# A change to a kernel

A Trainium2 kernel in raw Bass. Each change is traced through the code before it is run; then its result is given, and at the end why.

## The inputs

From the reference program:

~~~python
D_MODEL = 1024
BATCH = 1
SEQ = 2048
DEPTH = 1
CHUNK = 64
GM_BLOCK = 128
GM_HEADS = 4
GM_HEAD_DIM = 128
GM_DIM = GM_HEADS * GM_HEAD_DIM
HG_HEADS = 4
HG_DK = 128
HG_DV = 128
HG_FDIM = HG_HEADS * HG_DK
HG_IDIM = HG_HEADS * HG_DV
N_BRANCH = 2
D_FF = 2816
CONV_W = 3
EPS = 1e-6
TINY = 1e-30
LB_MAX = 0.999
IN_SIZES = (GM_DIM, GM_DIM, HG_FDIM, HG_FDIM, HG_IDIM, HG_IDIM, N_BRANCH * D_MODEL)
IN_COLS = 2 * GM_DIM + 2 * HG_FDIM + 2 * HG_IDIM + N_BRANCH * D_MODEL
kernel_name = "hybrid_gmlp_hgrn2_convffn_trunk"
_drawn_inputs = setup_inputs
def setup_inputs(seed: int = 0) -> dict:
    key = jax.random.key(seed)
    ks = jax.random.split(key, 20)
    f32 = jnp.float32
    def nrm(k, shape, scale):
        return jax.random.normal(k, shape, f32) * scale
    return {
        "x": nrm(ks[0], (BATCH, SEQ, D_MODEL), 1.0),
        "mix_norm": 1.0 + nrm(ks[1], (DEPTH, D_MODEL), 0.05),
        "w_in": nrm(ks[2], (DEPTH, D_MODEL, IN_COLS), D_MODEL ** -0.5),
        "gm_ln_g": 1.0 + nrm(ks[3], (DEPTH, GM_DIM), 0.05),
        "gm_ln_b": nrm(ks[4], (DEPTH, GM_DIM), 0.02),
        "gm_ws": nrm(ks[5], (DEPTH, GM_HEADS, GM_BLOCK, GM_BLOCK), GM_BLOCK ** -0.5),
        "gm_bs": 1.0 + nrm(ks[6], (DEPTH, GM_HEADS, GM_BLOCK), 0.1),
        "hg_lb_logits": nrm(ks[7], (DEPTH, HG_FDIM), 0.5),
        "hg_norm_g": 1.0 + nrm(ks[8], (DEPTH, HG_DV), 0.05),
        "w_br_gm": nrm(ks[9], (DEPTH, GM_DIM, D_MODEL), GM_DIM ** -0.5),
        "w_br_hg": nrm(ks[10], (DEPTH, HG_IDIM, D_MODEL), HG_IDIM ** -0.5),
        "w_out": nrm(ks[11], (DEPTH, D_MODEL, D_MODEL), D_MODEL ** -0.5),
        "ffn_norm": 1.0 + nrm(ks[12], (DEPTH, D_MODEL), 0.05),
        "w_up": nrm(ks[13], (DEPTH, D_MODEL, 2 * D_FF), D_MODEL ** -0.5),
        "conv_w": nrm(ks[14], (DEPTH, CONV_W, 2 * D_FF), CONV_W ** -0.5),
        "conv_b": nrm(ks[15], (DEPTH, 2 * D_FF), 0.02),
        "w_down": nrm(ks[16], (DEPTH, D_FF, D_MODEL), D_FF ** -0.5),
        "final_norm": 1.0 + nrm(ks[17], (D_MODEL,), 0.05),
    }
def setup_inputs(seed=0):
    import zlib
    import numpy as np
    out = dict(_drawn_inputs(seed))
    spreads = {}
    factors = {'gm_ln_g': 4.112,
     'gm_ln_b': 8.0,
     'hg_norm_g': 3.474,
     'conv_b': 4.232,
     'gm_bs': 2.955,
     'ffn_norm': 2.711}
    for name, (base, spread) in spreads.items():
        noise = np.random.default_rng([zlib.crc32(name.encode()), seed]).standard_normal(out[name].shape)
        drawn = base * np.exp(spread * noise) if base else spread * noise
        out[name] = __import__('jax').numpy.asarray(drawn.astype(out[name].dtype))
    for name, factor in factors.items():
        out[name] = (out[name] * factor).astype(out[name].dtype)
    return out
~~~

## The kernel

This version passes the check below. Parts that the changes do not touch are left out, as marked.

~~~python
import concourse.bass as bass
from concourse import mybir
F32 = mybir.dt.float32
F32R = mybir.dt.float32r
U32 = mybir.dt.uint32
ACT = mybir.ActivationFunctionType
ALU = mybir.AluOpType
P = 128
D = 1024
SEQ = 2048
TT = 512
NT = SEQ // TT
NC = TT // P
KD = D // P
NH = 4
FF = 2816
KF = FF // P
EPS = 1e-6
TINY = 1e-30
LB_MAX = 0.999
LEVELS = [1, 2, 4, 8, 16, 32, 64]
GM_CHUNK = 64
# ... lines 23 to 28 stand in the diff
UNITS = U_DOWN + 3 * KD
DOWN_SPLIT = [0, 8, 15, KF]
B_FRONT = 1
B_MIX = B_FRONT + 3 * NH
B_OUT = B_MIX + KD
B_UP = B_OUT + KD // 2
B_DOWN = B_UP + KF
B_TILE = B_DOWN + KD // 2 - B_FRONT
C_MIXN, C_FFNN, C_FINN = 0, KD, 2 * KD
# ... lines 38 to 42 left out
N_PAR = C_CB + 2 * KF
class Steps:
    def __init__(self, sem, names, head_start=0):
        self.sem, self.names, self.n, self.head_start = sem, names, 0, head_start
    def did(self, name):
        assert self.names[self.n % len(self.names)] == name, (self.names[self.n % len(self.names)], name)
        self.n += 1
        return self.sem, 1
    def at(self, name, turn):
        return self.sem, turn * len(self.names) + (self.names.index(name) + 1 + self.head_start)
    def before(self, turn):
        return self.sem, turn * len(self.names) + self.head_start
# ... lines 55 to 57 left out
def blocks(ap, s):
    return ap.rearrange("p (n s) -> p n s", s=s)
def spread(ap, s):
    return ap.unsqueeze(2).broadcast_to([P, ap.shape[1], s])
def build(nc, x_t, w_units, par, masks_in, ident_in, gm_wt, ln_b, gm_bs, out):
    top = [nc.sbuf_base + (-nc.sbuf_base) % 64]
    def place(name, shape, dt=F32, at=None):
        size = 4
        for n in shape[1:]:
            size *= n
        if at is None:
            at = top[0]
            top[0] += size + (-size) % 64
            assert top[0] <= nc.sbuf_usable_end, (name, top[0])
        return nc.alloc_sbuf_tensor_at(name, shape, dt, offset=at)
    def room(size):
        at = top[0]
        top[0] += size
        return at
    BLK = TT * 4
    raw = [place(f"raw{i}", [P, KD, P]) for i in range(2)]
    w_hi = [place(f"w_hi{i}", [P, KD, P], F32R) for i in range(2)]
    w_lo = [place(f"w_lo{i}", [P, KD, P], F32R) for i in range(2)]
    h_hi = place("h_hi", [P, KD, TT], F32R)
    at_lo = room(KD * BLK)
    h_lo = place("h_lo", [P, KD, TT], F32R, at_lo)
    x_in = place("x_in", [P, KD, TT], F32, at_lo)
    res = place("res", [P, KD, TT])
    carry = place("carry", [P, NH, P])
    state = place("state", [P, NC, P])
    halo = place("halo", [P, (NT + 1) * 2 * KF, 2])
    params = place("params", [P, N_PAR])
    lower = place("lower", [P, 4, NH])
    masks = place("masks", [P, NC * P + len(LEVELS) * NC * P // 2], U32)
    ident = place("ident", [P, P])
    ones = place("ones", [P, P])
    eps = place("eps", [P, 1])
    scratch = place("scratch", [P, 8])
    gm_w = place("gm_w", [P, NH, P])
    gm_b = place("gm_b", [P, NH, P])
# ... lines 98 to 103 stand in the diff
    a_hi = place("a_hi", [P, NH, TT], F32R, arena)
    a_lo = place("a_lo", [P, NH, TT], F32R, arena + 4 * BLK)
    b_hi = place("b_hi", [P, NH, TT], F32R, arena + 8 * BLK)
    b_lo = place("b_lo", [P, NH, TT], F32R, arena + 12 * BLK)
    y_at = arena + 16 * BLK
    y_hi = place("y_hi", [P, KD, TT], F32R, y_at)
    y_lo = place("y_lo", [P, KD, TT], F32R, y_at + KD * BLK)
# ... lines 111 to 123 left out
    v_tok = place("v_tok", [P, NC, NH * P], F32, y_at + 20 * BLK)
    late = y_at + 24 * BLK
    og_act = place("og_act", [P, TT], F32, late)
    i_tok = place("i_tok", [P, TT], F32, late + BLK)
    k_tok = place("k_tok", [P, TT], F32, late + 2 * BLK)
    scores = place("scores", [P, TT], F32, late + 3 * BLK)
    assert late + 4 * BLK <= arena + 2 * KF * BLK
    SLOT = BLK + 64
    pool = room(10 * SLOT)
    def temp(name, slot, width=TT):
        return place(name, [P, width], F32, pool + slot * SLOT)
# ... lines 135 to 161 stand in the diff
    head_dve = Steps(sem("head_dve"), ["k"] + names + ["m1", "m0", "m64", "m32", "m16", "m8", "m4", "m2", "st0", "st1",
                                                       "st2", "st3", "st4", "inv", "unit", "b", "b_hi", "b_lo"])
    gm_dve = Steps(sem("gm_dve"), [f"bn{c}" for c in range(NC)] + [f"ag{c}" for c in range(NC)] + ["inv"]
                   + [f"vn{c}" for c in range(NC)]
                   + [f"{n}{h}" for h in range(NH) for n in ("mix", "a", "a_hi", "a_lo")])
    gm_act = Steps(sem("gm_act"), ["std"])
    gm_pe = Steps(sem("gm_pe"), [f"mix{h}" for h in range(NH)])
    mix_dve = Steps(sem("mix_dve"), [f"{n}{j}" for j in range(2) for n in ("b", "a", "y", "y_hi", "y_lo")], 1)
# ... lines 170 to 180 stand in the diff
            names += ([f"f{c + 1}"] if c + 1 < a + 4 else []) + [f"lo{c}"]
# ... lines 182 to 190 stand in the diff
        return params[:, bass.ds(c + i, 1)]
    mask_of, at = {0: masks[:, 0:TT]}, TT
    for s in LEVELS:
        mask_of[s] = masks[:, at:at + TT // 2]
# ... lines 195 to 202 left out
    def _(sp):
        def load(unit, slot):
            sp.dma_start(raw[slot][:, :, :], w_units[unit]).then_inc(raw_in[slot], 16)
        def stream(t, first, last):
            with sp.Fori(0, (last - first) // 2) as i:
# ... lines 208 to 236 stand in the diff
                po.tensor_tensor(w_lo[j][:, :, :], raw[j][:, :, :], w_hi[j][:, :, :].bitcast(F32),
                                 ALU.subtract).then_inc(lo_made, 1)
    @block.scalar
    def _(act):
        def weights_hi(t, u, i=0):
            slot = u % 2
            act.wait_ge(unit_done, t * UNITS + i + (u + 1))
# ... lines 244 to 271 stand in the diff
                u = h * 6
                weights_hi(t, 0, u)
                act.activation(sig_f[:, :], bank[0][:, :], ACT.Sigmoid).then_inc(*head_act.did("sig_f"))
                act.activation(sig_nf[:, :], bank[0][:, :], ACT.Sigmoid, scale=-1.0).then_inc(evac[0], 1)
# ... lines 276 to 282 left out
                act.activation(i_tok[:, :], bank[2][:, :], ACT.Copy).then_inc(*head_act.did("i_tok"))
                weights_hi(t, 4, u)
                act.activation(v_act[:, :], bank[0][:, :], ACT.Gelu).then_inc(evac[0], 1)
                act.wait_ge(*head_pe.at("k_tok", it))
# ... lines 287 to 313 stand in the diff
                    act.wait_ge(evac[j], t * B_TILE + p + (B_OUT + 1))
                    act.wait_ge(*res_dve.before(t * (2 * KD) + p * 2 + j))
                    act.activation(sq_r[:, :], res[:, p * 2 + j, :],
                                   ACT.Square).then_inc(*res_act.did("sq"))
            norm_rms(t * 2 + 1)
            norm_hi(t * 2 + 1, 0, KD)
            with act.Fori(0, KF) as f:
                it = t * KF + f
# ... lines 322 to 330 left out
            for p in range(KD // 2):
                for j in range(2):
                    for part in range(3):
                        weights_hi(t, U_DOWN + 6 * p + 3 * j + part)
                        if p == 1 and part < 2:
                            for c in range(4 * j + 2 * part, 4 * j + 2 * part + 2):
                                pre_square(t + 1, c)
                        if p == 2 and j == 0 and part == 0:
                            norm_rms(t * 2 + 2)
                        if p >= 2 and j == 0 and part < 2:
                            norm_hi(t * 2 + 2, 4 * (p - 2) + 2 * part, 4 * (p - 2) + 2 * part + 2)
                    c = 2 * p + j
# ... lines 343 to 364 stand in the diff
                    whole(c + 1)
                dve.wait_ge(*norm_act.at(f"hi{c}", turn))
                dve.tensor_tensor(h_lo[:, c, :], h_f32[c % 2][:, :], h_hi[:, c, :].bitcast(F32),
# ... lines 368 to 380 stand in the diff
        dve.reciprocal(lower[:, 2, :], lower[:, 1, :]).then_inc(pro_dve, 1)
        dve.wait_ge(pro_dve, 3)
        dve.tensor_tensor(lower[:, 3, :], lower[:, 1, :], lower[:, 2, :], ALU.mult).then_inc(pro_dve, 1)
        dve.wait_ge(pro_dve, 4)
        dve.tensor_tensor(lower[:, 1, :], lower[:, 3, :], lower[:, 3, :], ALU.subtract).then_inc(pro_dve, 1)
        dve.wait_ge(pro_dve, 5)
# ... lines 387 to 402 stand in the diff
                it = t * NH + h
                used = t * B_TILE + h * 3 + B_FRONT
                keep = lower[:, 3, bass.ds(h, 1)]
                def then(name):
# ... lines 407 to 458 left out
                dve.tensor_tensor(o_unit[:, :], o_rms[:, :], bank[4][:, :], ALU.mult).then_inc(*head_dve.did("unit"))
# ... lines 460 to 463 left out
                dve.tensor_scalar(b_hi[:, h, :], b_f32[:, :], 1.0, None, ALU.mult).then_inc(*head_dve.did("b_hi"))
# ... lines 465 to 467 left out
            dve.wait_ge(*head_act.at("v_tok", t * NH + (NH - 1)))
            for c in range(NC):
                dve.bn_stats(out=stats[:, c, :], in_=v_tok[:, c, :]).then_inc(*gm_dve.did(f"bn{c}"))
            dve.wait_ge(*gm_dve.at(f"bn{NC - 1}", t))
# ... lines 472 to 477 stand in the diff
            for c in range(NC):
                dve.tensor_scalar(v_tok[:, c, :], v_tok[:, c, :], moments[:, c, 0:1], spreads[:, 1, c:c + 1],
                                  ALU.subtract, ALU.mult).then_inc(*gm_dve.did(f"vn{c}"))
            for h in range(NH):
# ... lines 482 to 486 left out
                dve.wait_ge(*gm_dve.at(f"mix{h}", t))
                dve.tensor_tensor(a_f32[:, :], gm_mix[:, :], u_act[:, h, :], ALU.mult).then_inc(*gm_dve.did(f"a{h}"))
                dve.wait_ge(*gm_dve.at(f"a{h}", t))
                dve.tensor_copy(a_hi[:, h, :], a_f32[:, :]).then_inc(*gm_dve.did(f"a_hi{h}"))
# ... lines 491 to 515 stand in the diff
                dve.wait_ge(*zero_dve.at("sum_out", t))
                dve.wait_ge(res_in, t * 16 + 16)
                for j in range(2):
                    dve.wait_ge(unit_done, t * UNITS + p * 2 + (U_OUT + j + 1))
# ... lines 520 to 522 left out
                    dve.tensor_tensor(sum_r[:, :], sum_r[:, :], sq_r[:, :], ALU.add).then_inc(*res_dve.did("sum"))
# ... lines 524 to 548 left out
            dve.memset(sum_r[:, :], 0.0).then_inc(*zero_dve.did("sum_down"))
            dve.memset(sum_n[:, :], 0.0).then_inc(*zero_dve.did("sum_n"))
            dve.wait_ge(*zero_dve.at("sum_n", t))
            for p in range(KD // 2):
                if p == 2:
                    norm_inv(t * 2 + 2)
                if p >= 2:
                    norm_parts(t * 2 + 2, x_in, C_MIXN, 4 * (p - 2), 4 * (p - 1))
                for j in range(2):
                    if p == 1:
                        for c in range(4 * j, 4 * j + 4):
                            pre_sum(t + 1, c)
                    c = 2 * p + j
                    dve.wait_ge(unit_done, t * UNITS + (U_DOWN + 3 * c + 3))
# ... lines 563 to 574 stand in the diff
            slot = u % 2
            if ready is None:
                pe.wait_ge(hi_made, t * UNITS + i + (u + 1))
                for k in range(n):
                    pe.matmul(dst, w_hi[slot][:, off + k, :], rhs_hi(k), start=first and k == 0, stop=False)
                    pe.matmul(dst, w_hi[slot][:, off + k, :], rhs_lo(k), start=False, stop=False)
                pe.wait_ge(lo_made, t * UNITS + i + (u + 1))
                for k in range(n):
                    mm = pe.matmul(dst, w_lo[slot][:, off + k, :], rhs_hi(k), start=False, stop=last and k == n - 1)
# ... lines 584 to 601 stand in the diff
            return mm
        def level(s):
            dst = level_out(s)
            for c in range(NC):
# ... lines 606 to 626 stand in the diff
                pe.wait_ge(evac[0], used + 2)
                flip(bank[2], i_raw).then_inc(*head_pe.did("i_tok"))
                pe.wait_ge(*head_dve.at("qr1", it))
                level(1).then_inc(*head_pe.did("s1"))
                for c in range(NC):
                    cols = slice(c * P, (c + 1) * P)
                    mm = pe.matmul(bank[4][:, cols], kp[1][:, cols], q0[:, cols], start=True, stop=True)
# ... lines 634 to 638 left out
                for a, b in ((64, 32), (16, 8), (4, 2)):
                    level(a)
                    level(b).then_inc(*head_pe.did(f"s{a}_{b}"))
# ... lines 642 to 648 stand in the diff
                    mm = pe.matmul(bank[2][:, cols], k_tok[:, cols], i_tok[:, cols], start=True, stop=True)
                mm.then_inc(*head_pe.did("update"))
                for c in range(NC):
                    cols = slice(c * P, (c + 1) * P)
                    pe.matmul(bank[4][:, cols], i_tok[:, cols], scores[:, cols], start=True, stop=False)
# ... lines 654 to 699 stand in the diff
            def down(c, i, ready=None):
                j = c % 2
                for part in range(3):
                    a, b = DOWN_SPLIT[part], DOWN_SPLIT[part + 1]
                    if part == 2 and ready:
                        pe.wait_ge(*ready)
                    products(t, U_DOWN + 3 * c + part, i, bank[j][:, :], lambda k: g_hi[:, a + k, :],
                             lambda k: g_lo[:, a + k, :], b - a, first=part == 0, last=part == 2)
            pe.wait_ge(*up_dve.at("g_lo", t * KF + (KF - 2)))
            for c in range(4):
# ... lines 710 to 722 stand in the diff
    import numpy as np
    return np.asarray(a).reshape(-1, P).T
def _units(inputs):
    import numpy as np
    def unit(w, col, k0=0, k1=None):
        a = np.asarray(w)[k0 * P:None if k1 is None else k1 * P, col * P:(col + 1) * P]
        return a.reshape(-1, P, P).transpose(1, 0, 2)
    w_in, w_up, w_down = inputs["w_in"][0], inputs["w_up"][0], inputs["w_down"][0]
    u_at, v_at, q_at, f_at, i_at, og_at = (NH * n for n in range(6))
    ga_at, gb_at = 6 * NH, 6 * NH + KD
    out = np.zeros((UNITS + 2, P, KD, P), np.float32)
    n = 0
    for h in range(NH):
# ... lines 736 to 749 stand in the diff
    for f in range(KF):
        out[n], out[n + 1] = unit(w_up, f), unit(w_up, KF + f)
        n += 2
# ... lines 753 to 770 left out
    inputs = {k: np.asarray(v) for k, v in inputs.items()}
    x_t = np.zeros((NT + 1, P, KD, TT), np.float32)
    x_t[:NT] = inputs["x"][0].reshape(NT, TT, KD, P).transpose(0, 3, 2, 1)
    par = np.zeros((P, N_PAR), np.float32)
    for at, a in ((C_MIXN, inputs["mix_norm"][0]), (C_FFNN, inputs["ffn_norm"][0]), (C_FINN, inputs["final_norm"]),
                  (C_LB, inputs["hg_lb_logits"][0]), (C_LNG, inputs["gm_ln_g"][0]), (C_HGN, inputs["hg_norm_g"][0]),
                  (C_CW, inputs["conv_w"][0]), (C_CB, inputs["conv_b"][0])):
# ... lines 778 to 797 left out
~~~

## The check

Each version is built for the chip and then run in the instruction-level simulator with its race detector on. The run must end, and the outputs must be finite and agree with the reference within bounds. A version can fail by a data race, a semaphore race, a deadlock, NaN or inf, wrong values, a read of memory that it has not written, or a refusal by the build. The simulator fills memory that was never written with NaN and refuses most reads of bytes that still belong to an earlier tile. The race detector takes semaphore waits and drains, with what follows from them, as order. Queue order serves between TensorE's matmuls and transposes, except in the row-tile case below; on another engine it does not order a compute instruction's write after an earlier compute instruction's read, whatever the distance. It also counts as data races, when nothing orders them, two engines on one PSUM bank and 32-partition quadrant, reads included; two matmuls from different row tiles of one tiling mode into one bank and quadrant; and two Pool instructions in which different Q7 cores both read or both write the same 16 partitions, the cores being counted from each operand's start partition. A wait on an engine's compute instruction covers its earlier compute instructions. Most reads of SBUF or PSUM bytes last written under another tensor's name are refused, padding included.

## Change 1, to the kernel above

~~~diff
--- before.py
+++ after.py
@@ -23,6 +23,8 @@
 GM_BANKS = (2, 3, 5, 7)
 U_FRONT = 0
 U_MIX = U_FRONT + 6 * NH
+G_UNIT = [0, 4, 10, 16]
+B_UNIT = [8, 14, 20, 22]
 U_OUT = U_MIX + 3 * KD
 U_UP = U_OUT + KD
 U_DOWN = U_UP + 2 * KF
@@ -98,6 +100,9 @@
     stats = place("stats", [P, NC, 6])
     moments = place("moments", [P, NC, 2])
     spreads = place("spreads", [P, 2, NC])
+    tok_n = place("tok_n", [P, 2, NC])
+    tok_r = place("tok_r", [P, 2, NC])
+    sum_r = place("sum_r", [P, TT])
     arena = room(2 * KF * BLK)
     g_hi = place("g_hi", [P, KF, TT], F32R, arena)
     g_lo = place("g_lo", [P, KF, TT], F32R, arena + KF * BLK)
@@ -135,27 +140,31 @@
     sig_f, sig_nf, sig_q, sig_og = (temp(n, i) for i, n in enumerate(("sig_f", "sig_nf", "sig_q", "sig_og")))
     i_raw, v_act, o_sq, o_rms = temp("i_raw", 4), temp("v_act", 5), temp("o_sq", 6), temp("o_rms", 7)
     o_unit, b_f32 = temp("o_unit", 8), temp("b_f32", 9)
-    sq_n, sum_n, rms_n, inv_n = temp("sq_n", 0), temp("sum_n", 1), temp("rms_n", 2), temp("inv_n", 3)
+    sum_n, diag_n = temp("sum_n", 1), temp("diag_n", 3)
     h_f32 = [temp("h_f32a", 4), temp("h_f32b", 5)]
-    sq_r, rms_r, inv_r, sum_r = temp("sq_r", 6), temp("rms_r", 7), temp("inv_r", 8), temp("sum_r", 9)
+    sq_r, diag_r = temp("sq_r", 6), temp("diag_r", 7)
     conv = [temp("conv0", 0), temp("conv1", 1)]
     silu, g_f32 = temp("silu", 2), temp("g_f32", 3)
     z = [temp("z0", 4, TT + 2), temp("z1", 5, TT + 2)]
-    gate_a, gate_b = [temp("ga0", 0), temp("ga1", 1)], [temp("gb0", 2), temp("gb1", 3)]
+    gate_a = [[temp("ga00", 0), temp("ga01", 1)], [place(f"ga1{j}", [P, TT], F32, late + j * BLK) for j in range(2)]]
+    gate_b = [[temp("gb00", 2), temp("gb01", 3)],
+              [place(f"gb1{j}", [P, TT], F32, late + (2 + j) * BLK) for j in range(2)]]
     gm_mix, a_f32 = temp("gm_mix", 8), temp("a_f32", 9)
     br_b, br_a, y_f32 = temp("br_b", 4), temp("br_a", 5), temp("y_f32", 6)
-    lnb_row, bs_row = temp("lnb_row", 0), temp("bs_row", 1)
+    lnb_row, bs_row = temp("lnb_row", 0), temp("bs_row", 2)
     bank = [nc.alloc_psum_tensor(f"bank{i}", [P, TT], F32) for i in range(8)]
     def sem(name):
         return nc.alloc_semaphore(name)
-    consts_in, x_next_in, res_in, out_sent = sem("consts_in"), sem("x_next_in"), sem("res_in"), sem("out_sent")
+    par_in, consts_in, res_in, out_sent = sem("par_in"), sem("consts_in"), sem("res_in"), sem("out_sent")
+    ident_here = sem("ident_here")
+    x_next_in = [sem("x_next_in0"), sem("x_next_in1")]
     raw_in = [sem("raw_in0"), sem("raw_in1")]
     hi_made, lo_made, unit_done = sem("hi_made"), sem("lo_made"), sem("unit_done")
     evac = [sem("evac0"), sem("evac1")]
-    N_CONST = 16 * 6
-    head_act = Steps(sem("head_act"), ["sig_f", "sig_q", "sig_og", "i_tok", "k_tok", "v_tok", "o_sq", "o_rms"])
-    head_pe = Steps(sem("head_pe"), ["i_tok", "s1", "diag", "k_tok", "s64_32", "s16_8", "s4_2", "v_tok", "update",
-                                     "o", "o_sum"])
+    N_CONST = 16 * 4
+    head_act = Steps(sem("head_act"), ["sig_f", "sig_q", "sig_og", "i_tok", "k_tok", "o_sq", "v_tok", "o_rms"])
+    head_pe = Steps(sem("head_pe"), ["i_tok", "s1", "diag", "k_tok", "s64_32", "s16_8", "s4_2", "update",
+                                     "o", "v_tok", "o_sum"])
     names = ["forget", "floor", "qp1"]
     for s in LEVELS:
         names += [f"qr{s}", f"qp{2 * s}", f"kl{2 * s}", f"kr{2 * s}", f"t{2 * s}"]
@@ -170,11 +179,11 @@
     res_act = Steps(sem("res_act"), ["sq"])
     res_dve = Steps(sem("res_dve"), ["sum"], 1)
     zero_dve = Steps(sem("zero_dve"), ["scores", "sum_out", "sum_down", "sum_n"])
-    norm_pe = Steps(sem("norm_pe"), ["ssq"])
+    norm_pe = Steps(sem("norm_pe"), ["ssq", "spread"])
     norm_act = Steps(sem("norm_act"), ["rms"] + [f"hi{c}" for c in range(KD)])
     pre_act = Steps(sem("pre_act"), ["sq"])
     pre_dve = Steps(sem("pre_dve"), ["sum"], 1)
-    names = ["inv"]
+    names = ["inv", "diag"]
     for a in range(0, KD, 4):
         names.append(f"f{a}")
         for c in range(a, a + 4):
@@ -182,9 +191,9 @@
     norm_dve = Steps(sem("norm_dve"), names)
     up_act = Steps(sem("up_act"), ["silu"])
     up_dve = Steps(sem("up_dve"), ["c0", "d0", "e0", "c1", "d1", "e1", "g", "g_hi", "g_lo"], 1)
-    fin_pe, fin_act = Steps(sem("fin_pe"), ["ssq"]), Steps(sem("fin_act"), ["rms"])
-    fin_dve = Steps(sem("fin_dve"), ["inv"] + [f"o{c}" for c in range(KD)], 1)
-    pro_dve, pro_act, pro_pe = sem("pro_dve"), sem("pro_act"), sem("pro_pe")
+    fin_pe, fin_act = Steps(sem("fin_pe"), ["ssq", "spread"]), Steps(sem("fin_act"), ["rms"])
+    fin_dve = Steps(sem("fin_dve"), ["inv", "diag"] + [f"o{c}" for c in range(KD)], 1)
+    pro_dve, pro_act, pro_pe, pro_pool = sem("pro_dve"), sem("pro_act"), sem("pro_pe"), sem("pro_pool")
     def par_col(c, n=1):
         return params[:, c:c + n]
     def par_dyn(c, i):
@@ -208,29 +217,39 @@
                 for j in range(2):
                     sp.wait_ge(lo_made, t * UNITS + i * 2 + (first + j + 1))
                     load(i * 2 + (first + j + 2), j)
-        for a, b in ((params[:, :], par), (masks[:, :], masks_in), (ident[:, :], ident_in), (gm_w[:, :, :], gm_wt),
-                     (lnb_row[:, :], ln_b.broadcast_to([P, NH * P])), (bs_row[:, :], gm_bs.broadcast_to([P, NH * P]))):
-            sp.dma_start(a, b).then_inc(consts_in, 16)
-        sp.dma_start(x_in[:, :, :], x_t[0]).then_inc(x_next_in, 16)
+        def load_x(tile):
+            for j in range(2):
+                part = slice(j * KD // 2, (j + 1) * KD // 2)
+                sp.dma_start(x_in[:, part, :], x_t[tile, :, part, :]).then_inc(x_next_in[j], 16)
+        load_x(0)
+        sp.dma_start(params[:, :], par).then_inc(par_in, 16)
+        sp.dma_start(ident[:, :], ident_in).then_inc(ident_here, 16)
         load(0, 0)
         load(1, 1)
+        for a, b in ((gm_w[:, :, :], gm_wt), (lnb_row[:, :], ln_b.broadcast_to([P, NH * P])),
+                     (bs_row[:, :], gm_bs.broadcast_to([P, NH * P])), (masks[:, :], masks_in)):
+            sp.dma_start(a, b).then_inc(consts_in, 16)
         with sp.Fori(0, NT) as t:
-            stream(t, 0, 12)
-            sp.wait_ge(*fin_dve.before(t))
-            sp.wait_ge(pro_dve, 1)
+            stream(t, 0, 36)
+            sp.wait_ge(*fin_dve.before(t + 1))
             sp.dma_start(out[t], res[:, :, :]).then_inc(out_sent, 16)
-            stream(t, 12, 24)
+            stream(t, 36, 44)
             sp.wait_ge(out_sent, t * 16 + 16)
             sp.dma_start(res[:, :, :], x_t[t]).then_inc(res_in, 16)
-            stream(t, 24, U_DOWN + 4)
+            stream(t, 44, U_DOWN + 4)
             sp.wait_ge(unit_done, t * UNITS + U_DOWN)
-            sp.dma_start(x_in[:, :, :], x_t[t + 1]).then_inc(x_next_in, 16)
+            load_x(t + 1)
             stream(t, U_DOWN + 4, UNITS)
-        sp.wait_ge(*fin_dve.before(NT))
-        sp.dma_start(out[NT], res[:, :, :]).then_inc(out_sent, 16)
-        sp.wait_ge(out_sent, 16 * (NT + 1))
+        for c in range(0, KD, 2):
+            sp.wait_ge(*fin_dve.at(f"o{c + 1}", NT))
+            sp.dma_start(out[NT, :, c:c + 2, :], res[:, c:c + 2, :]).then_inc(out_sent, 16)
+        sp.wait_ge(out_sent, 16 * (NT + KD // 2))
     @block.gpsimd
     def _(po):
+        po.memset(carry[:, :, :], 0.0).then_inc(pro_pool, 1)
+        po.memset(halo[:, 0:2 * KF, :], 0.0).then_inc(pro_pool, 1)
+        po.memset(res[:, :, :], 0.0).then_inc(pro_pool, 1)
+        po.memset(sum_r[:, :], 0.0).then_inc(pro_pool, 1)
         with po.Fori(0, (NT * UNITS + 2) // 2) as i:
             for j in range(2):
                 po.wait_ge(hi_made, i * 2 + (j + 1))
@@ -244,28 +263,30 @@
             act.wait_ge(raw_in[slot], t * (8 * UNITS) + i * 8 + 16 * (u // 2 + 2))
             act.activation(w_hi[slot][:, :, :], raw[slot][:, :, :], ACT.Copy).then_inc(hi_made, 1)
         def pre_square(turn, c):
-            act.wait_ge(x_next_in, turn * 16 + 16)
-            act.wait_ge(*pre_dve.before(turn * KD + c))
-            act.activation(sq_n[:, :], x_in[:, c, :], ACT.Square).then_inc(*pre_act.did("sq"))
+            if c % (KD // 2) == 0:
+                act.wait_ge(x_next_in[c // (KD // 2)], turn * 16 + 16)
+            if c >= 2:
+                act.wait_ge(*pre_dve.before(turn * KD + c - 1))
+            act.activation(h_f32[c % 2][:, :], x_in[:, c, :], ACT.Square).then_inc(*pre_act.did("sq"))
         def norm_rms(turn):
             act.wait_ge(*norm_pe.at("ssq", turn))
-            act.activation(rms_n[:, :], bank[2][:, :], ACT.Sqrt, bias=eps[:, 0:1],
+            act.activation(tok_n[:, 0, :], bank[2][:, 0:NC], ACT.Sqrt, bias=eps[:, 0:1],
                            scale=1.0 / D).then_inc(*norm_act.did("rms"))
         def norm_hi(turn, a, b):
             for c in range(a, b):
                 act.wait_ge(*norm_dve.at(f"f{c}", turn))
                 act.activation(h_hi[:, c, :], h_f32[c % 2][:, :], ACT.Copy).then_inc(*norm_act.did(f"hi{c}"))
+        for c in range(KD):
+            pre_square(0, c)
         for j in range(2):
             act.sem_inc(evac[j], 1)
             act.wait_ge(raw_in[j], 16)
             act.activation(w_hi[j][:, :, :], raw[j][:, :, :], ACT.Copy).then_inc(hi_made, 1)
+        act.wait_ge(pro_dve, 1)
+        norm_rms(0)
+        norm_hi(0, 0, KD)
         act.wait_ge(pro_dve, 2)
         act.activation(lower[:, 1, :], lower[:, 0, :], ACT.Exp).then_inc(pro_act, 1)
-        act.wait_ge(pro_pe, 1)
-        for c in range(KD):
-            pre_square(0, c)
-        norm_rms(0)
-        norm_hi(0, 0, KD)
         with act.Fori(0, NT) as t:
             with act.Fori(0, NH) as h:
                 it = t * NH + h
@@ -287,27 +308,37 @@
                 act.activation(k_tok[:, :], bank[2][:, :], ACT.Copy).then_inc(*head_act.did("k_tok"))
                 weights_hi(t, 5, u)
                 act.activation(u_act[:, h, :], bank[1][:, :], ACT.Gelu).then_inc(evac[1], 1)
+                act.wait_ge(*head_pe.at("o", it))
+                act.activation(o_sq[:, :], bank[4][:, :], ACT.Square).then_inc(*head_act.did("o_sq"))
                 act.wait_ge(*head_pe.at("v_tok", it))
                 act.activation(v_tok[:, :, bass.ts(h, P)], blocks(bank[3][:, :], P),
                                ACT.Copy).then_inc(*head_act.did("v_tok"))
-                act.wait_ge(*head_pe.at("o", it))
-                act.activation(o_sq[:, :], bank[4][:, :], ACT.Square).then_inc(*head_act.did("o_sq"))
                 act.wait_ge(*head_pe.at("o_sum", it))
                 act.activation(o_rms[:, :], bank[5][:, :], ACT.Sqrt, bias=eps[:, 0:1],
                                scale=1.0 / P).then_inc(*head_act.did("o_rms"))
             act.wait_ge(*gm_dve.at(f"ag{NC - 1}", t))
             act.activation(spreads[:, 0, :], moments[:, :, 1], ACT.Sqrt, bias=eps[:, 0:1]).then_inc(*gm_act.did("std"))
-            def mix_pair(t, it, u):
-                act.wait_ge(*mix_dve.before(it))
-                for j in range(2):
-                    weights_hi(t, U_MIX + 2 * j, u)
-                    act.activation(gate_a[j][:, :], bank[0][:, :], ACT.Sigmoid).then_inc(evac[0], 1)
-                    weights_hi(t, U_MIX + 2 * j + 1, u)
-                    act.activation(gate_b[j][:, :], bank[1][:, :], ACT.Sigmoid).then_inc(evac[1], 1)
-                for j in range(2):
-                    weights_hi(t, U_MIX + 4 + j, u)
-            with act.Fori(0, KD // 2) as p:
-                mix_pair(t, t * (KD // 2) + p, p * 6)
+            def gates(p):
+                if p >= 2:
+                    act.wait_ge(*mix_dve.before(t * (KD // 2) + (p - 1)))
+                for j in range(2):
+                    weights_hi(t, U_MIX + G_UNIT[p] + 2 * j)
+                    act.activation(gate_a[p % 2][j][:, :], bank[0][:, :], ACT.Sigmoid).then_inc(evac[0], 1)
+                    weights_hi(t, U_MIX + G_UNIT[p] + 2 * j + 1)
+                    act.activation(gate_b[p % 2][j][:, :], bank[1][:, :], ACT.Sigmoid).then_inc(evac[1], 1)
+            def branches(p):
+                for j in range(2):
+                    weights_hi(t, U_MIX + B_UNIT[p] + j)
+            def final_rms(turn):
+                act.wait_ge(*fin_pe.at("ssq", turn))
+                act.activation(tok_r[:, 0, :], bank[6][:, 0:NC], ACT.Sqrt, bias=eps[:, 0:1],
+                               scale=1.0 / D).then_inc(*fin_act.did("rms"))
+            final_rms(t)
+            gates(0)
+            for p in range(1, KD // 2):
+                gates(p)
+                branches(p - 1)
+            branches(KD // 2 - 1)
             with act.Fori(0, KD // 2) as p:
                 for j in range(2):
                     weights_hi(t, U_OUT + j, p * 2)
@@ -343,22 +374,29 @@
                     act.wait_ge(evac[j], t * B_TILE + (B_DOWN + p + 1))
                     act.wait_ge(*res_dve.before(t * (2 * KD) + KD + c))
                     act.activation(sq_r[:, :], res[:, c, :], ACT.Square).then_inc(*res_act.did("sq"))
-            act.wait_ge(*fin_pe.at("ssq", t))
-            act.activation(rms_r[:, :], bank[3][:, :], ACT.Sqrt, bias=eps[:, 0:1],
-                           scale=1.0 / D).then_inc(*fin_act.did("rms"))
+        final_rms(NT)
     @block.vector
     def _(dve):
+        def inverse(tok, diag, steps, turn):
+            dve.reciprocal(tok[:, 1, :], tok[:, 0, :]).then_inc(*steps.did("inv"))
+            dve.wait_ge(*steps.at("inv", turn))
+            dve.tensor_tensor(blocks(diag[:, :], P), ident[:, :].unsqueeze(1).broadcast_to([P, NC, P]),
+                              spread(tok[:, 1, :], P), ALU.mult).then_inc(*steps.did("diag"))
         def pre_sum(turn, c):
             dve.wait_ge(*pre_act.at("sq", turn * KD + c))
-            dve.tensor_tensor(sum_n[:, :], sum_n[:, :], sq_n[:, :], ALU.add).then_inc(*pre_dve.did("sum"))
+            dve.wait_ge(*pre_dve.before(turn * KD + c))
+            dve.tensor_tensor(sum_n[:, :], sum_n[:, :], h_f32[c % 2][:, :], ALU.add).then_inc(*pre_dve.did("sum"))
         def norm_inv(turn):
             dve.wait_ge(*norm_act.at("rms", turn))
-            dve.reciprocal(inv_n[:, :], rms_n[:, :]).then_inc(*norm_dve.did("inv"))
+            inverse(tok_n, diag_n, norm_dve, turn)
         def norm_parts(turn, src, col, a, b):
             def whole(c):
-                dve.wait_ge(*norm_dve.at(f"lo{c - 2}" if c > 1 else "inv", turn))
+                if c == 0:
+                    dve.wait_ge(*norm_pe.at("spread", turn))
+                else:
+                    dve.wait_ge(*norm_dve.at(f"lo{c - 2}" if c > 1 else "diag", turn))
                 dve.scalar_tensor_tensor(out=h_f32[c % 2][:, :], in0=src[:, c, :], scalar=par_col(col + c),
-                                         in1=inv_n[:, :], op0=ALU.mult, op1=ALU.mult).then_inc(*norm_dve.did(f"f{c}"))
+                                         in1=bank[3][:, :], op0=ALU.mult, op1=ALU.mult).then_inc(*norm_dve.did(f"f{c}"))
             whole(a)
             for c in range(a, b):
                 if c + 1 < b:
@@ -368,13 +406,17 @@
                                   ALU.subtract).then_inc(*norm_dve.did(f"lo{c}"))
         for steps in (mix_dve, res_dve, pre_dve, up_dve, fin_dve):
             dve.sem_inc(steps.sem, steps.head_start)
-        dve.memset(res[:, :, :], 0.0).then_inc(pro_dve, 1)
-        dve.memset(carry[:, :, :], 0.0)
-        dve.memset(halo[:, 0:2 * KF, :], 0.0)
+        dve.memset(sum_n[:, :], 0.0)
         dve.memset(ones[:, :], 1.0)
-        dve.memset(eps[:, :], EPS)
-        dve.wait_ge(consts_in, N_CONST)
-        dve.memset(gm_w[GM_CHUNK:P, :, 0:GM_CHUNK], 0.0)
+        dve.memset(eps[:, :], EPS).then_inc(pro_dve, 1)
+        dve.wait_ge(pro_dve, 1)
+        for c in range(KD):
+            pre_sum(0, c)
+        dve.wait_ge(ident_here, 16)
+        dve.wait_ge(par_in, 16)
+        norm_inv(0)
+        norm_parts(0, x_in, C_MIXN, 0, KD // 2)
+        norm_parts(0, x_in, C_MIXN, KD // 2, KD)
         lb = par_col(C_LB, NH)
         dve.tensor_tensor(lower[:, 0, :], lb, lb, ALU.subtract).then_inc(pro_dve, 1)
         dve.wait_ge(pro_act, 1)
@@ -387,16 +429,12 @@
         dve.tensor_scalar(lower[:, 2, :], lower[:, 1, :], 0.0, LB_MAX, ALU.max, ALU.min).then_inc(pro_dve, 1)
         dve.wait_ge(pro_dve, 6)
         dve.tensor_scalar(lower[:, 3, :], lower[:, 2, :], -1.0, 1.0, ALU.mult, ALU.add).then_inc(pro_dve, 1)
+        dve.wait_ge(consts_in, N_CONST)
+        dve.memset(gm_w[GM_CHUNK:P, :, 0:GM_CHUNK], 0.0).then_inc(pro_dve, 1)
         dve.wait_ge(pro_pe, 1)
-        dve.tensor_tensor(gm_b[:, :, :], blocks(bank[3][:, :], P), blocks(bs_row[:, :], P), ALU.add).then_inc(pro_dve, 1)
-        dve.wait_ge(pro_dve, 8)
-        dve.memset(sum_n[:, :], 0.0).then_inc(pro_dve, 1)
+        dve.tensor_tensor(gm_b[:, :, :], blocks(bank[4][:, :], P), blocks(bs_row[:, :], P), ALU.add).then_inc(pro_dve, 1)
+        dve.wait_ge(pro_pool, 4)
         dve.wait_ge(pro_dve, 9)
-        for c in range(KD):
-            pre_sum(0, c)
-        norm_inv(0)
-        norm_parts(0, x_in, C_MIXN, 0, KD // 2)
-        norm_parts(0, x_in, C_MIXN, KD // 2, KD)
         with dve.Fori(0, NT) as t:
             dve.memset(scores[:, :], 0.0).then_inc(*zero_dve.did("scores"))
             with dve.Fori(0, NH) as h:
@@ -472,6 +510,8 @@
             dve.memset(scratch[:, 0:1], 0.0)
             for c in range(NC):
                 dve.bn_aggr(out=moments[:, c, :], in_=stats[:, c, :]).then_inc(*gm_dve.did(f"ag{c}"))
+            dve.wait_ge(*fin_act.at("rms", t))
+            inverse(tok_r, diag_r, fin_dve, t)
             dve.wait_ge(*gm_act.at("std", t))
             dve.reciprocal(spreads[:, 1, :], spreads[:, 0, :]).then_inc(*gm_dve.did("inv"))
             dve.wait_ge(*gm_dve.at("inv", t))
@@ -491,25 +531,30 @@
                 dve.wait_ge(*gm_dve.at(f"a_hi{h}", t))
                 dve.tensor_tensor(a_lo[:, h, :], a_f32[:, :], a_hi[:, h, :].bitcast(F32),
                                   ALU.subtract).then_inc(*gm_dve.did(f"a_lo{h}"))
-            with dve.Fori(0, KD // 2) as p:
-                it = t * (KD // 2) + p
+            def final_out(turn):
+                dve.wait_ge(*fin_pe.at("spread", turn))
+                for c in range(KD):
+                    dve.scalar_tensor_tensor(out=res[:, c, :], in0=res[:, c, :], scalar=par_col(C_FINN + c),
+                                             in1=bank[4][:, :], op0=ALU.mult,
+                                             op1=ALU.mult).then_inc(*fin_dve.did(f"o{c}"))
+            final_out(t)
+            for p in range(KD // 2):
                 def then(name):
-                    dve.wait_ge(*mix_dve.at(name, it))
-                for j in range(2):
-                    dve.wait_ge(unit_done, t * UNITS + p * 6 + (U_MIX + 4 + j + 1))
-                    dve.wait_ge(evac[1], t * B_TILE + p * 2 + (B_MIX + j + 1))
-                    dve.tensor_tensor(br_b[:, :], gate_b[j][:, :], bank[4 + j][:, :],
+                    dve.wait_ge(*mix_dve.at(name, t * (KD // 2) + p))
+                for j in range(2):
+                    dve.wait_ge(unit_done, t * UNITS + (U_MIX + B_UNIT[p] + j + 1))
+                    dve.wait_ge(evac[1], t * B_TILE + (B_MIX + 2 * p + j + 1))
+                    dve.tensor_tensor(br_b[:, :], gate_b[p % 2][j][:, :], bank[4 + j][:, :],
                                       ALU.mult).then_inc(*mix_dve.did(f"b{j}"))
-                    dve.tensor_tensor(br_a[:, :], gate_a[j][:, :], bank[6 + j][:, :],
+                    dve.tensor_tensor(br_a[:, :], gate_a[p % 2][j][:, :], bank[6 + j][:, :],
                                       ALU.mult).then_inc(*mix_dve.did(f"a{j}"))
                     then(f"a{j}")
                     dve.tensor_tensor(y_f32[:, :], br_a[:, :], br_b[:, :], ALU.add).then_inc(*mix_dve.did(f"y{j}"))
                     then(f"y{j}")
-                    block_c = p * 2 + j
-                    dve.tensor_scalar(y_hi[:, block_c, :], y_f32[:, :], 1.0, None,
-                                      ALU.mult).then_inc(*mix_dve.did(f"y_hi{j}"))
+                    c = 2 * p + j
+                    dve.tensor_copy(y_hi[:, c, :], y_f32[:, :]).then_inc(*mix_dve.did(f"y_hi{j}"))
                     then(f"y_hi{j}")
-                    dve.tensor_tensor(y_lo[:, block_c, :], y_f32[:, :], y_hi[:, block_c, :].bitcast(F32),
+                    dve.tensor_tensor(y_lo[:, c, :], y_f32[:, :], y_hi[:, c, :].bitcast(F32),
                                       ALU.subtract).then_inc(*mix_dve.did(f"y_lo{j}"))
             dve.memset(sum_r[:, :], 0.0).then_inc(*zero_dve.did("sum_out"))
             with dve.Fori(0, KD // 2) as p:
@@ -563,12 +608,9 @@
                     dve.tensor_tensor(res[:, c, :], res[:, c, :], bank[j][:, :], ALU.add).then_inc(evac[j], 1)
                     dve.wait_ge(*res_act.at("sq", t * (2 * KD) + KD + c))
                     dve.tensor_tensor(sum_r[:, :], sum_r[:, :], sq_r[:, :], ALU.add).then_inc(*res_dve.did("sum"))
-            dve.wait_ge(*fin_act.at("rms", t))
-            dve.reciprocal(inv_r[:, :], rms_r[:, :]).then_inc(*fin_dve.did("inv"))
-            dve.wait_ge(*fin_dve.at("inv", t))
-            for c in range(KD):
-                dve.scalar_tensor_tensor(out=res[:, c, :], in0=res[:, c, :], scalar=par_col(C_FINN + c),
-                                         in1=inv_r[:, :], op0=ALU.mult, op1=ALU.mult).then_inc(*fin_dve.did(f"o{c}"))
+        dve.wait_ge(*fin_act.at("rms", NT))
+        inverse(tok_r, diag_r, fin_dve, NT)
+        final_out(NT)
     @block.tensor
     def _(pe):
         def products(t, u, i, dst, rhs_hi, rhs_lo, n, first=True, last=True, off=0, ready=None, done=True):
@@ -584,18 +626,26 @@
             else:
                 pe.wait_ge(lo_made, t * UNITS + i + (u + 1))
                 for k in range(n):
-                    pe.wait_ge(*ready(k))
+                    pe.wait_ge(*ready[0](k))
                     pe.matmul(dst, w_hi[slot][:, off + k, :], rhs_hi(k), start=first and k == 0, stop=False)
-                    pe.matmul(dst, w_hi[slot][:, off + k, :], rhs_lo(k), start=False, stop=False)
-                    mm = pe.matmul(dst, w_lo[slot][:, off + k, :], rhs_hi(k), start=False, stop=last and k == n - 1)
+                    pe.matmul(dst, w_lo[slot][:, off + k, :], rhs_hi(k), start=False, stop=False)
+                    pe.wait_ge(*ready[1](k))
+                    mm = pe.matmul(dst, w_hi[slot][:, off + k, :], rhs_lo(k), start=False, stop=last and k == n - 1)
             if done:
                 mm.then_inc(unit_done, 1)
         def from_h(t, u, i, b, uses, ready=None):
             pe.wait_ge(evac[b], uses)
             products(t, u, i, bank[b][:, :], lambda k: h_hi[:, k, :], lambda k: h_lo[:, k, :], KD, ready=ready)
-        def norm_sum(turn):
-            mm = pe.matmul(bank[2][:, :], ones[:, :], sum_n[:, :], start=True, stop=True)
-            mm.then_inc(*norm_pe.did("ssq"))
+        def token_sums(dst, sums):
+            for c in range(NC):
+                mm = pe.matmul(dst[:, c:c + 1], sums[:, c * P:(c + 1) * P], ones[:, 0:1], start=True, stop=True)
+            return mm
+        def norm_spread(turn):
+            pe.wait_ge(*norm_dve.at("diag", turn))
+            pe.matmul(bank[3][:, :], ones[:, :], diag_n[:, :], start=True, stop=True).then_inc(*norm_pe.did("spread"))
+        def final_spread(turn):
+            pe.wait_ge(*fin_dve.at("diag", turn))
+            pe.matmul(bank[4][:, :], ones[:, :], diag_r[:, :], start=True, stop=True).then_inc(*fin_pe.did("spread"))
         def flip(dst, src):
             for c in range(NC):
                 mm = pe.transpose(dst[:, c * P:(c + 1) * P], src[:, c * P:(c + 1) * P], ident[:, :])
@@ -606,21 +656,22 @@
                 mm = pe.matmul(dst[:, c * P // 2:(c + 1) * P // 2], kp[s][:, c * P:(c + 1) * P],
                                q_right[s][:, c * P // 2:(c + 1) * P // 2], start=True, stop=True)
             return mm
+        pe.wait_ge(*pre_dve.at("sum", KD - 1))
+        token_sums(bank[2], sum_n).then_inc(*norm_pe.did("ssq"))
+        norm_spread(0)
         pe.wait_ge(consts_in, N_CONST)
-        pe.wait_ge(pro_dve, 2)
+        pe.wait_ge(pro_dve, 8)
         for h in range(NH):
-            mm = pe.matmul(bank[3][:, h * P:(h + 1) * P], lnb_row[:, h * P:(h + 1) * P], gm_w[:, h, :],
+            mm = pe.matmul(bank[4][:, h * P:(h + 1) * P], lnb_row[:, h * P:(h + 1) * P], gm_w[:, h, :],
                            start=True, stop=True)
         mm.then_inc(pro_pe, 1)
-        pe.wait_ge(*pre_dve.at("sum", KD - 1))
-        norm_sum(0)
         with pe.Fori(0, NT) as t:
             with pe.Fori(0, NH) as h:
-                pe.wait_ge(*norm_dve.at(f"lo{KD - 1}", t * 2))
                 it = t * NH + h
                 u = h * 6
                 used = t * B_TILE + h * 3 + B_FRONT
-                from_h(t, 0, u, 0, used)
+                from_h(t, 0, u, 0, used, (lambda k: norm_act.at(f"hi{k}", t * 2),
+                                          lambda k: norm_dve.at(f"lo{k}", t * 2)))
                 from_h(t, 1, u, 1, used)
                 from_h(t, 2, u, 0, used + 1)
                 from_h(t, 3, u, 1, used + 1)
@@ -642,7 +693,6 @@
                 from_h(t, 5, u, 1, used + 2)
                 pe.wait_ge(evac[0], used + 3)
                 pe.wait_ge(*head_dve.at("m2", it))
-                flip(bank[3], v_act).then_inc(*head_pe.did("v_tok"))
                 pe.wait_ge(*head_act.at("k_tok", it))
                 for c in range(NC):
                     cols = slice(c * P, (c + 1) * P)
@@ -654,46 +704,68 @@
                     pe.wait_ge(*head_dve.at(f"st{c}", it))
                     mm = pe.matmul(bank[4][:, cols], state[:, c, :], qp[:, cols], start=False, stop=True)
                 mm.then_inc(*head_pe.did("o"))
+                flip(bank[3], v_act).then_inc(*head_pe.did("v_tok"))
                 pe.wait_ge(*head_act.at("o_sq", it))
                 pe.wait_ge(*head_dve.at("st4", it))
                 pe.matmul(bank[5][:, :], ones[:, :], o_sq[:, :], start=True,
                           stop=True).then_inc(*head_pe.did("o_sum"))
-            def gates(u, used):
-                for j in range(2):
-                    from_h(t, U_MIX + 2 * j, u, 0, used + j)
-                    from_h(t, U_MIX + 2 * j + 1, u, 1, used + j)
+            def gates(u, uses):
+                for j in range(2):
+                    from_h(t, U_MIX + 2 * j, u, 0, uses + j)
+                    from_h(t, U_MIX + 2 * j + 1, u, 1, uses + j)
             def branches(u, it, a_ready=None):
                 pe.wait_ge(*mix_dve.before(it))
                 for j in range(2):
-                    products(t, U_MIX + 4 + j, u, bank[4 + j][:, :], lambda k: b_hi[:, k, :],
+                    products(t, U_MIX + j, u, bank[4 + j][:, :], lambda k: b_hi[:, k, :],
                              lambda k: b_lo[:, k, :], NH, done=False)
-                    products(t, U_MIX + 4 + j, u, bank[6 + j][:, :], lambda k: a_hi[:, k, :],
+                    products(t, U_MIX + j, u, bank[6 + j][:, :], lambda k: a_hi[:, k, :],
                              lambda k: a_lo[:, k, :], NH, off=NH, ready=a_ready if j == 0 else None)
-            gates(0, t * B_TILE + B_MIX)
+            pe.wait_ge(*res_dve.before(t * (2 * KD)))
+            token_sums(bank[6], sum_r).then_inc(*fin_pe.did("ssq"))
+            gates(G_UNIT[0], t * B_TILE + B_MIX)
+            final_spread(t)
             pe.wait_ge(*gm_dve.at(f"vn{NC - 1}", t))
             for h in range(NH):
                 for c in range(NC):
                     mm = pe.matmul(bank[GM_BANKS[h]][:, c * P:(c + 1) * P], v_tok[:, c, h * P:(h + 1) * P],
                                    gm_w[:, h, :], start=True, stop=True)
                 mm.then_inc(*gm_pe.did(f"mix{h}"))
+            gates(G_UNIT[1], t * B_TILE + (B_MIX + 2))
             pe.wait_ge(*head_dve.at("b_lo", t * NH + (NH - 1)))
-            branches(0, t * (KD // 2), lambda k: gm_dve.at(f"a_lo{k}", t))
-            with pe.Fori(1, KD // 2) as p:
-                gates(p * 6, t * B_TILE + p * 2 + B_MIX)
-                branches(p * 6, t * (KD // 2) + p)
+            pe.wait_ge(*fin_dve.before(t + 1))
+            branches(B_UNIT[0], t * (KD // 2), (lambda k: gm_dve.at(f"a_lo{k}", t),) * 2)
+            with pe.Fori(0, KD // 2 - 2) as p:
+                gates(p * (G_UNIT[3] - G_UNIT[2]) + G_UNIT[2], t * B_TILE + p * 2 + (B_MIX + 4))
+                branches(p * (G_UNIT[3] - G_UNIT[2]) + B_UNIT[1], t * (KD // 2) + p + 1)
+            branches(B_UNIT[3], t * (KD // 2) + (KD // 2 - 1))
             def project(i, uses, ready=None):
                 for j in range(2):
                     pe.wait_ge(evac[j], uses)
                     products(t, U_OUT + j, i, bank[j][:, :], lambda k: y_hi[:, k, :], lambda k: y_lo[:, k, :], KD,
                              ready=ready if j == 0 else None)
-            project(0, t * B_TILE + B_OUT, lambda k: mix_dve.at(f"y_lo{k % 2}", t * (KD // 2) + k // 2))
+            project(0, t * B_TILE + B_OUT, (lambda k: mix_dve.at(f"y_hi{k % 2}", t * (KD // 2) + k // 2),
+                                            lambda k: mix_dve.at(f"y_lo{k % 2}", t * (KD // 2) + k // 2)))
             with pe.Fori(1, KD // 2) as p:
                 project(p * 2, t * B_TILE + p + B_OUT)
             pe.wait_ge(*res_dve.before(t * (2 * KD) + KD))
-            pe.matmul(bank[2][:, :], ones[:, :], sum_r[:, :], start=True, stop=True).then_inc(*norm_pe.did("ssq"))
-            ready = lambda k: norm_dve.at(f"lo{k}", t * 2 + 1)
-            from_h(t, U_UP, 0, 0, t * B_TILE + B_UP, ready=ready)
-            from_h(t, U_UP + 1, 0, 1, t * B_TILE + B_UP)
+            token_sums(bank[2], sum_r).then_inc(*norm_pe.did("ssq"))
+            norm_spread(t * 2 + 1)
+            for j in range(2):
+                pe.wait_ge(evac[j], t * B_TILE + B_UP)
+                pe.wait_ge(lo_made, t * UNITS + (U_UP + j + 1))
+            for k in range(KD + 1):
+                for j, b in ((0, k), (1, k - 1)):
+                    if not 0 <= b < KD:
+                        continue
+                    if j == 0:
+                        pe.wait_ge(*norm_act.at(f"hi{b}", t * 2 + 1))
+                    pe.matmul(bank[j][:, :], w_hi[j][:, b, :], h_hi[:, b, :], start=b == 0, stop=False)
+                    pe.matmul(bank[j][:, :], w_lo[j][:, b, :], h_hi[:, b, :], start=False, stop=False)
+                    if j == 0:
+                        pe.wait_ge(*norm_dve.at(f"lo{b}", t * 2 + 1))
+                    mm = pe.matmul(bank[j][:, :], w_hi[j][:, b, :], h_lo[:, b, :], start=False, stop=b == KD - 1)
+                    if b == KD - 1:
+                        mm.then_inc(unit_done, 1)
             with pe.Fori(1, KF) as f:
                 for j in range(2):
                     from_h(t, U_UP + j, f * 2, j, t * B_TILE + f + B_UP)
@@ -710,13 +782,15 @@
                 pe.wait_ge(evac[c % 2], t * B_TILE + (B_DOWN + c // 2))
                 down(c, 0, up_dve.at("g_lo", t * KF + (KF - 1)) if c == 0 else None)
             pe.wait_ge(*pre_dve.before((t + 1) * KD + KD))
-            norm_sum(t * 2 + 2)
+            token_sums(bank[2], sum_n).then_inc(*norm_pe.did("ssq"))
+            norm_spread(t * 2 + 2)
             with pe.Fori(2, KD // 2) as p:
                 for c in range(2):
                     pe.wait_ge(evac[c], t * B_TILE + p + B_DOWN)
                     down(c, p * 6)
-            pe.wait_ge(*res_dve.before(t * (2 * KD) + 2 * KD))
-            pe.matmul(bank[3][:, :], ones[:, :], sum_r[:, :], start=True, stop=True).then_inc(*fin_pe.did("ssq"))
+        pe.wait_ge(*res_dve.before(NT * 2 * KD))
+        token_sums(bank[6], sum_r).then_inc(*fin_pe.did("ssq"))
+        final_spread(NT)
     block.__exit__(None, None, None)
 _ORDER = ("x_t", "w_units", "par", "masks_in", "ident_in", "gm_wt", "ln_b", "gm_bs")
 def _columns(a):
@@ -736,14 +810,14 @@
         for at in (f_at, q_at, i_at, og_at, v_at, u_at):
             out[n] = unit(w_in, at + h)
             n += 1
-    for c in range(0, KD, 2):
-        for at in (ga_at + c, gb_at + c, ga_at + c + 1, gb_at + c + 1):
-            out[n] = unit(w_in, at)
-            n += 1
+    for p in range(KD // 2):
         for j in range(2):
-            out[n, :, :NH] = unit(inputs["w_br_hg"][0], c + j)
-            out[n, :, NH:] = unit(inputs["w_br_gm"][0], c + j)
-            n += 1
+            c = 2 * p + j
+            out[n + G_UNIT[p] + 2 * j] = unit(w_in, ga_at + c)
+            out[n + G_UNIT[p] + 2 * j + 1] = unit(w_in, gb_at + c)
+            out[n + B_UNIT[p] + j, :, :NH] = unit(inputs["w_br_hg"][0], c)
+            out[n + B_UNIT[p] + j, :, NH:] = unit(inputs["w_br_gm"][0], c)
+    n += 3 * KD
     for c in range(KD):
         out[n] = unit(inputs["w_out"][0], c)
         n += 1
~~~

### Trace

1. Hunks in order.
 - Constants `G_UNIT`, `B_UNIT` lay out the 24 mix units.
 - New SBUF: `tok_n`, `tok_r` (32 B each) and a private `sum_r` (2 KiB). `sum_n` stays in slot 1, `diag_n` takes 3, `diag_r` 7, and `bs_row` moves to 2. Gates are double-buffered into `late`.
 - Semaphores: `par_in`, `ident_here`, `x_next_in[2]`, `pro_pool`; N_CONST is 64. Head step orders are permuted, and "spread" and "diag" steps are added.
 - SP: new load order. The output of tile t-1 leaves after unit 36, and the final output goes in 4 parts.
 - Pool: four memsets.
 - ACT: squares go into `h_f32`, rms goes on [P,4], and gates are unrolled.
 - DVE: `inverse`, prologue reordered, `final_out(t)` after the gm work.
 - PE: `token_sums`, spread matmuls, UP units 0 and 1 interleaved, branches reordered.
 - Host: units repacked.

2. Unit layout. Gates of p=0..3 start at 0, 4, 10, 16 and cover 0-3, 4-7, 10-13, 16-19. Branches cover 8-9, 14-15, 20-21, 22-23. All 24 are covered once. ACT order is gates0, gates1, br0, gates2, br1, gates3, br2, br3: 0-3, 4-7, 8-9, 10-13, 14-15, 16-19, 20-21, 22-23. PE runs gates 0 and 4, branches 8; the loop p=0 gives gates 10, branches 14; p=1 gives gates 16, branches 14+6=20; then `branches(B_UNIT[3])` at 22. The orders match. Slot parity: `u % 2` in PE `products` uses U_MIX+j, and the i offsets are all even, so it closes.

3. `evac` counts. PE gates uses are B_MIX+j, then B_MIX+2, then p*2+B_MIX+4. Each gates call raises each evac by 2. DVE waits evac[1] >= t*B_TILE+B_MIX+2p+j+1 before reading gate_b[p][j]: before tile 0's mix evac[1] is B_MIX=13, and gate_b[0][0] raises it to 14. gate_a is earlier on ACT, so the wait covers it.

4. Can gates(p) on ACT overwrite a gate before its DVE read? For p=2, `mix_dve.before(t*4+1)` with 10 names means value 11, the end of turn 0. For p=3 it is the end of turn 1. For p=0 and 1 there is no wait: gate_a[0] is slots 0,1, gate_b[0] slots 2,3, and gate_x[1] overlays og_act, i_tok, k_tok, scores. Slots 0-3 hold sig_f, sig_nf, sig_q, sig_og, read by DVE in the last head. ACT waits `gm_dve ag3`, which is later on DVE than all head work, so DVE's reads are ordered. `scores` and `i_tok` readers on PE: DVE's "unit" read bank 4 after o_rms, which follows PE o_sum, after "o" and "update". That closes on completion semaphores. Slots 0-3 from the previous up loop (`conv`, `silu`) lie earlier still.

5. `late` region against `g_hi`/`g_lo`, `y_*` and v_tok: v_tok is at y_at+20 BLK, 4 BLK, ending at `late`. Gates 1 sit beyond it, so v_tok stays intact for the gm matmuls. Next tile's scores memset was there before.

6. Slots under `diag_r` (7) and `gm_mix` (8). diag_r overlays o_rms, whose DVE reader is "unit" of head 3, on DVE itself. Is the write ordered after that read by a wait? `inverse(tok_r...)` follows `gm_dve.at("bn3")` and `fin_act rms`. The unit result is awaited before "b" (lines 460-463 are left out) and b_hi and b_lo follow, with ACT's ag3 wait covering earlier DVE, and fin rms comes after ag3 on ACT. So the wait on rms carries order. PE reads diag_r, then raises spread. Next writer of slot 7 is o_rms in tile t+1, far after DVE's spread wait.

7. `final_rms(t)` waits fin_pe ssq. PE waits res_dve.before(t*16); for t=0 this is value 1, by the head start. `token_sums(bank[6], sum_r)` reads sum_r written by Pool's memset. Is Pool to PE ordered? DVE waits `pro_pool` 4 before its Fori, and PE consumed DVE head semaphores in tile 0 that follow, so this closes. For t=0, sum_r=0 gives rms = sqrt(EPS), inverse 1000, finite; res = 0 gives 0 in out[0]. x_t[t] is output slot t with the final at NT, so out[0] is discarded.

8. Bank 6 at tile t: earlier users are GM_BANKS (2,3,5,7), branches 6+j, and level outputs, unseen. `token_sums` at tile start of mix writes bank 6 while DVE may read it as a level output in head 3? PE passed `st4` of the last head before o_sum, and st4 follows every level mask step, so the reads are done. ACT reads bank 6 [0:4]; the next PE write to bank 6 is branches 0's a part, which waits `mix_dve.before`, gm a_lo, and `fin_dve.before(t+1)`. fin_dve rises after rms, so ACT's read is finished.

9. Bank 4: `final_spread(t)` writes it. Prior reader is DVE "unit" of head 3, reading bank 4. PE waits fin_dve diag, later on DVE. ACT's o_sq was awaited. Readers are `final_out` on DVE; branches write bank 4 after `fin_dve.before(t+1)`: fin has 10 names and head start 1, so value (t+1)*10+1, all o0..o7. Closed.

10. GM mixes use banks 2,3,5,7: bank 5's prior reader is ACT o_rms, earlier than std. PE waits vn3, which follows std. Bank 7 from level outputs is likewise behind st4.

11. Deadlock question around fin. DVE waits fin_act rms(t) before `std`; ACT does ag3, std, then final_rms. PE: ssq is issued after head 3's o_sum, with no dependency on DVE. gates(0) on PE waits evac[0]=B_MIX, raised by the heads. `final_spread` waits diag: DVE gets rms and proceeds. PE's gates(0) second pair needs ACT sigmoid, which comes after final_rms. No cycle. PE gm mixes come next, then gates(1), then branches. DVE's gm a-work waits gm_pe mix, then final_out, then mix p=0.
 SP: stream to 36 needs lo_made up to unit 35 (mix unit 11), i.e. through gates(2) partially. Stream(0,36) ends waiting lo_made 36 and loading units 36 and 37. Those hi's need unit_done of 10 mix units, none needing SP's store. Next `fin_dve.before(t+1)` is reached by then.

12. The store then reads res, `out_sent` is awaited, and x_t[t] is loaded after stream to 44. Value t*16+16 holds. Do `res_in` waits precede the OUT stage? DVE waits res_in before adding, and units load through 44+; OUT unit U_OUT=48 waits for 8 heads. SP issues the res load before loading unit 46, with no cycle. out_sent final: NT + 4 sends times 16, matching `NT + KD // 2`.

13. `sum_r`: DVE memset "sum_out" follows final_out and mix. PE's token_sums(bank 6) read of sum_r precedes ssq → rms → DVE, so it is ordered. `sum_down` is at lines left out; ssq for norm t*2+1 precedes norm_act, likewise. The last tile reads sum_r after res_dve.before.

14. `sum_n` in slot 1 and `lnb_row` in slots 0. `lnb_row` and `bs_row` are [P,512], one slot each. DMA writes lnb_row slot 0, bs_row slot 2, sum_n slot 1, diag_n slot 3, h_f32 4,5: disjoint. ACT's first write of slot 0 (sig_f) follows PE's read of lnb_row: ACT waits hi units done, and PE's unit_done follows. bs_row (slot 2) against sig_q: DVE reads bs_row after pro_pe, before its Fori. ACT writes sig_q when bank 1 has unit 1. What orders sig_q after DVE's gm_b read? PE's first from_h waits evac and lo7, which DVE raised before gm_b. PE raises pro_pe, then runs units 0 and 1. ACT writes sig_f into slot 0, `sig_nf` into slot 1, `sig_q` into slot 2. Is there a DVE wait on ACT in between? ACT's line 276-282 are left out; `weights_hi` waits only unit_done and raw. Sig_f/sig_q may wait on previous DVE head work such as `head_dve.before(it)`, which at it=0 is 0 with no head start. In the old code norm_parts came after gm_b, so PE's lo7 wait carried that order. Now gm_b moved after norm_parts and nothing printed replaces it.

15. Is another chain present? `evac` for bank 1 starts at 1 from ACT or the DVE? `act.sem_inc(evac[j], 1)` is ACT's. PE waits: consts_in, pro_dve 8, evac, lo_made, hi/lo norms. pro_dve 8 is the gm_w memset, before the gm_b tensor_tensor. So sig_q into slot 2 has no order after the gm_b read of `bs_row`, unless the left-out lines 276-282 wait on DVE. The reverse timing is benign: gm_b is short, 24 matmuls per unit are long. But for this pair the detector follows semaphore waits and drains only. A DVE-dependent wait before sig_q, e.g. on "forget" of head 0, would sit after gm_b on DVE and close it.

16. Same question for bank 4: gm_b reads bank 4, and PE next writes bank 4 after `head_dve.at("qr1", it)`, later on DVE. That closes.

17. Other places. Pool `carry`, `halo`, `res` reach DVE by pro_pool 4. `masks` are read by DVE after consts_in. `ones` is read by PE after pre sums. `eps` is read by ACT after pro_dve 1. In pre_square, h_f32[c%2] is reused: c waits pre_dve.before(c-1), value c, meaning sums 0..c-2 done. For turn t+1, c=0,1 have no wait: slots 4,5 hold `z0`, `z1`, last read by DVE in the up loop; ACT has waited `res_dve.before` at p=0 down, later on DVE. norm_parts' `whole(0)` write of h_f32[0] follows rms. `spread` operands broadcast legally: ident [P,4,P] step 0 and tok [P,4,P].

18. Bank 3 for the norm spread: read by DVE until f7, then written by level(1), after the head_dve wait on qr1. In the up stage norm_spread(2t+1) writes bank 3 after gm's read. Bank 2 column writes with start=True on each column clear only bits; data of earlier columns stays. f32 lhsT 128x128 with a 1-column rhs is legal.

19. Weighing. One loose point is slot 2: DVE's `bs_row` read against ACT's `sig_q`. The left-out lines between sig_nf and i_tok hold the sig_q write and its waits, and cannot settle it. The risk is real. The rest of the version is careful, down to `bs_row` moving off slot 1. The forecast leans slightly to a pass, with a data race on slot 2 as the main alternative.

Verdict before the run: it passes the check (chance of passing: 57 in 100).

### Result

The version failed with a data race.

~~~text
RaceCondition: Single-core race (core 0)
WRITE(sig_q_118) without proper synchronization with prior op READ(bs_row_152) which is DVE instruction #37, but this WRITE is only synchronized with DVE instructions through #36.
Prior Instruction I-1256 : DVE TensorTensor wait:S[pro_pe]>=1 out=[dt.float32@gm_b_70_set:[[512, 128], [1, 512]]] in=[dt.float32@bank4_set:[[512, 128], [1, 512]], dt.float32@bs_row_152_set:[[512, 128], [1, 512]]] op=AluOpType.add  update:S[pro_dve]++1
Current Instruction I-449 : ACT Activation out=[dt.float32@sig_q_118_set:[[512, 128], [1, 512]]] in=[dt.float32@bank1_set:[[512, 128], [1, 512]], 0, 1, 0] func=ActivationFunctionType.Sigmoid  update:S[head_act]++1
~~~

## Why change 1 failed

Another version passed the same check. Against the failing version (the hunks that bear on the fault; 3 others are left out):

~~~diff
--- before.py
+++ after.py
@@ -287,6 +287,8 @@
         norm_hi(0, 0, KD)
         act.wait_ge(pro_dve, 2)
         act.activation(lower[:, 1, :], lower[:, 0, :], ACT.Exp).then_inc(pro_act, 1)
+        act.wait_ge(pro_pool, 4)
+        act.wait_ge(pro_dve, 9)
         with act.Fori(0, NT) as t:
             with act.Fori(0, NH) as h:
                 it = t * NH + h
~~~

The message names ACT's first `sig_q` write against DVE's `gm_b` add, which reads `bs_row`. The change moves `bs_row` to slot 2, `sig_q`'s bytes, and moves `norm_parts(0, ...)` ahead of the add.

DVE signals the `gm_w` memset with pro_dve 8 and the add with pro_dve 9. PE waits for 8, raises `pro_pe`, and goes on to units 0 and 1. Its `lo{k}` waits and ACT's `f{c}` waits are now met before the add. ACT therefore inherits DVE order only up to the memset, likely the #36 of the message; the add is #37.

Before the change, `norm_parts` followed the add and a `pro_dve` 9 wait, so those same waits covered it.

`act.wait_ge(pro_dve, 9)` before ACT's head loop is a cure: the add is the ninth increment. `act.wait_ge(pro_pool, 4)` does not concern this pair.

The deciding rule is the checker's: between engines, order comes from waits and drains, and what follows from them. The Trainium skill's architecture overview also calls unsynchronised concurrent access a real hazard. On a chip nothing enforces the order, yet ACT needs unit 1, after 48 matmuls on PE, while the add needs only `pro_pe`. Corruption looks unlikely by timing; not run.

The trace in hindsight. Step 14 found the exact pair and the lost order, and step 15 correctly noted that pro_dve 8 is the memset. Step 19 then assumed that unseen lines might close it and leaned to a pass: "cannot settle it".

The printed code gave strong evidence otherwise. The old order protected the prologue through `norm_parts`, so the head loop needed no wait of its own. `head_dve` is built with no head start, so a buffer-free wait such as `head_dve.before(it)` asks for 0 in turn 0. A wait on a turn-0 head result, step 15's way out, would close it, but the `sig_q` write needs no such result.

Step 14 credited only PE's wait; ACT's own `norm_dve.at(f"f{c}", turn)` in `norm_hi` also carried the old order. Step 15 called the timing benign, which gives no order to the checker. Step 12's "OUT unit U_OUT=48 waits for 8 heads" is false: there are four heads per tile, and the output products wait on `y_hi` and `y_lo`. Four smaller statements are also wrong, and none bears on the fault. Step 7 equates `x_t[t]` with output slot t, but the result of tile t is stored in `out[t + 1]`. Step 8 lists GM_BANKS (2, 3, 5, 7) among the users of bank 6, which is not in that tuple. Step 11 says that ssq has no dependency on DVE, but PE first waits `res_dve.before(t * (2 * KD))`, a count from the previous tile. Step 13 says that `sum_down` is at left-out lines, but its memset is printed.

To carry over. When a prologue instruction moves behind the one whose semaphore later engines wait on, list every buffer it reads and check that the first overwriter of each shared slot still waits for it. A head-start-free `before` wait gives no protection in turn 0.
